# A change to a kernel

A Trainium2 kernel in raw Bass. Each change is traced through the code before it is run; then its result is given, and at the end why.

## The inputs

From the reference program:

~~~python
D_MODEL = 1024
BATCH = 1
SEQ = 256
DEPTH = 1
GRID_W = 64
CTX_LEN = 256
EPS = 1e-6
N_MOD = 6
SGU_WIDTH = 1024
SGU_CHUNK = 128
SGU_GROUPS = 8
SGU_GROUP_DIM = SGU_WIDTH // SGU_GROUPS
GLA_HEADS = 4
GLA_KEY_DIM = D_MODEL // 2
GLA_VAL_DIM = D_MODEL
GLA_HEAD_K = GLA_KEY_DIM // GLA_HEADS
GLA_HEAD_V = GLA_VAL_DIM // GLA_HEADS
GLA_RANK = 16
GLA_GATE_NORMALIZER = 16.0
GLA_CHUNK = 64
D_FF = 2816
CONV_K = 3
IN_SPLITS = (SGU_WIDTH, SGU_WIDTH, GLA_KEY_DIM, GLA_VAL_DIM, D_MODEL, D_MODEL, GLA_KEY_DIM, GLA_VAL_DIM, 2 * GLA_RANK)
D_IN = sum(IN_SPLITS)
OFF_KVG = sum(IN_SPLITS[:6])
DEPTH_2 = 2
N_MIXERS = 2
N_META = 16
GDN_HEADS = 8
GDN_HEAD_DIM = 128
GDN_WIDTH = GDN_HEADS * GDN_HEAD_DIM
GDN_CONV = 4
CHUNK = 64
META_PAD = (-N_META) % CHUNK
SC_WIDTH = D_MODEL
SC_CONV = 3
FFN_CONV = 3
N_LAYERS_A = (DEPTH_2 + 1) // 2
N_LAYERS_B = DEPTH_2 // 2
ALPHA = (2.0 * DEPTH_2) ** 0.25
BETA_INIT = (8.0 * DEPTH_2) ** -0.25
LN_EPS = 1e-5
RMS_EPS = 1e-6
L2_EPS = 1e-6
def setup_inputs(seed=0):
    out = dict(first_inputs(seed))
    for name, value in second_inputs(seed + 1).items():
        if name != "x":
            out[name + "_2"] = value
    return out
def setup_inputs(seed=0):
    import zlib
    import numpy as np
    out = dict(_drawn_inputs(seed))
    spreads = {}
    factors = {'c_ctx': 3.712,
     'b_ada': 4.296,
     'sgu_ln_g': 7.745,
     'sgu_ln_b': 64.0,
     'sgu_b': 3.903,
     'gla_b2': 8.0,
     'gla_norm_g': 4.202,
     'ffn_conv_b': 8.0,
     'a_norm_2': 22.965}
    for name, (base, spread) in spreads.items():
        noise = np.random.default_rng([zlib.crc32(name.encode()), seed]).standard_normal(out[name].shape)
        drawn = base * np.exp(spread * noise) if base else spread * noise
        out[name] = __import__('jax').numpy.asarray(drawn.astype(out[name].dtype))
    for name, factor in factors.items():
        out[name] = (out[name] * factor).astype(out[name].dtype)
    return out
~~~

## The kernel

This version passes the check below. Parts that the changes do not touch are left out, as marked.

~~~python
from contextlib import ExitStack
import numpy as np
import concourse.bass as bass
from concourse import mybir
F32 = mybir.dt.float32
F32R = mybir.dt.float32r
I32 = mybir.dt.int32
ALU = mybir.AluOpType
ACT = mybir.ActivationFunctionType
ds = bass.ds
P = 128
D = 1024
# ... lines 13 to 56 left out
def bass_two_blocks(nc, a, out):
    ctx = ExitStack()
    with ctx:
# ... lines 60 to 224 left out
        hi_ready, lo_ready, unit_used, banks_free = sems("hi_ready lo_ready unit_used banks_free")
# ... lines 226 to 304 left out
        def in_halves(i, p):
            return i == 0 and 4 <= p < KF - 2
# ... lines 307 to 503 left out
        def _(pe):
# ... lines 505 to 561 left out
            def up(i, n, ops, split, conv0=0, val0=0, norm=None):
# ... lines 563 to 583 left out
                def pair_of_tiles(pair, p, early=False):
# ... lines 585 to 589 left out
                    step = tile_in_halves if in_halves(i, p) else tile
# ... lines 591 to 1285 left out
        def _(act):
# ... lines 1287 to 1293 left out
            def round_unit(u, s):
                act.wait_ge(landed[s], u * 4 + 16 - 4 * s)
                fn(w_hi[:, s], w_raw[:, s], ACT.Copy).then_inc(hi_ready, 1)
            def lin(name, evac, its=None, after=None):
                u0 = UNIT0[name]
                with act.Fori(*(its or (0, TILES_OF[name] // 4))) as it:
                    for s in range(SLOTS):
# ... lines 1301 to 1303 left out
                        round_unit(it * 4 + (u0 + s + 4), s)
                        if after is not None:
                            after(it * 4 + s)
            def down(i, after, its=(0, 2)):
                u0 = UNIT0[f"down{i}"]
                with act.Fori(*its) as it:
                    for j in range(4):
                        for b in range(3):
                            n = 3 * j + b
                            act.wait_ge(unit_used, it * 12 + (u0 + n + 1))
                            round_unit(it * 12 + (u0 + n + 4), n % SLOTS)
                        if after is not None:
                            after(it * 4 + j)
            def down_end(i, after):
                u0 = UNIT0[f"down{i}"]
                for n in range(12, 24):
                    act.wait_ge(unit_used, u0 + n + 1)
                    if u0 + n + 4 < UNITS:
                        round_unit(u0 + n + 4, n % SLOTS)
# ... lines 1323 to 1371 left out
            round_unit(0, 0)
            mod_rows(2)
            round_unit(1, 1)
            modulated(1)
            round_unit(2, 2)
            mod_rows(3)
            round_unit(3, 3)
# ... lines 1379 to 1386 left out
            def units(name, evac, a_, b_):
                u0 = UNIT0[name]
                for u in range(a_, b_):
                    act.wait_ge(unit_used, u0 + u + 1)
                    evac(u, u % SLOTS)
                    round_unit(u0 + u + 4, u % SLOTS)
# ... lines 1393 to 1485 left out
            act.wait_ge(vs_var, 2)
            for n in range(2):
                fn(mv[:, n, 2:3], mv[:, n, 1:2], ACT.Sqrt, bias=eps6[:, 0:1]).then_inc(vs_std, 1)
            nc.scalar.preload_act_table(ACT.Gelu)
            units("w_u", evac_u, 0, 1)
            keys(1, (2, 3))
            units("w_u", evac_u, 1, 4)
            context_state(1)
            units("w_u", evac_u, 4, 8)
            nc.scalar.preload_act_table(ACT.Silu)
            units("w_r", evac_r, 0, 8)
            nc.scalar.preload_act_table(ACT.Sigmoid)
            act.wait_ge(sgu_done, 4)
            for b in range(4):
                act.wait_ge(o_done, b + 1)
                fn(osq[:].rearrange("p h v t -> p (h v) t")[:, b::4], banks[4 + b][:, :].rearrange("p (k t) -> p k t", k=2),
                   ACT.Square).then_inc(osq_ready, 1)
            split(S_GU, half1[0], gu, gated, 0)
            lin("w_ga", lambda t, s: fn(ga[:, ds(t, 1)], banks[s][:, 0:N1].unsqueeze(1), ACT.Sigmoid).then_inc(banks_free, 1))
            for b in range(2):
                act.wait_ge(oms_done, b + 1)
                fn(orstd[:, 2 * b:2 * b + 2], banks[b][:, :].rearrange("p (h t) -> p h t", h=2), ACT.Sqrt,
                   bias=eps6[:, 0:1]).then_inc(ostd_ready, 1)
                act.wait_ge(ostd_ready, b + 1)
                act.sem_inc(banks_free, 3 if b else 1)
            nc.scalar.preload_act_table(ACT.Sigmoid)
            lin("w_gb", lambda t, s: fn(gb[:, ds(t, 1)], banks[s][:, 0:N1].unsqueeze(1), ACT.Sigmoid).then_inc(banks_free, 1))
            for k in range(KD):
                act.wait_ge(ob_ready, k % 4 + 1)
                if k >= 4:
                    act.wait_ge(split_ready, 8 * S_O + k - 3)
                fn(half0[0][:, k], pair_bank(k), ACT.Copy, scale=column("gla_norm_g", k)).then_inc(split_hi, 1)
            lin("w_br_a", None)
            def round_merged(t):
                act.wait_ge(merged, t + 1)
                fn(half1[0][:, t], pair_bank(t), ACT.Copy).then_inc(split_hi, 1)
            u0 = UNIT0["w_br_b"]
            for t in range(KD):
                act.wait_ge(unit_used, u0 + t + 1)
                if t:
                    round_merged(t - 1)
                if t == KD - 1:
                    round_merged(t)
                round_unit(u0 + t + 4, t % SLOTS)
            nc.scalar.preload_act_table(ACT.Sqrt)
            fn(n_hi[:, :, N1:], mod[:, 0, 24:32].unsqueeze(2).broadcast_to([P, KD, 2]), ACT.Copy)
            u0, t0 = UNIT0["w_o"], TILE0["w_o"]
            for t in range(KD):
                act.wait_ge(unit_used, u0 + t + 1)
                round_unit(u0 + t + 4, t % SLOTS)
                act.wait_ge(banks_free, t0 + t + 5)
                fn(sq[:, t, 0:N1], new_x(t), ACT.Square).then_inc(sq_ready, 1)
                fn(x[:, t], new_x(t), ACT.Copy)
                fn(n_hi[:, t, 0:N1], new_x(t), ACT.Copy, scale=gain[:, 2, t:t + 1]).then_inc(split_hi, 1)
            root(RMS_F, N1, 0)
            act.wait_ge(unit_used, UNIT0["up0"] + 1)
            round_unit(UNIT0["up0"] + 4, 0)
            for k in range(KD):
                act.wait_ge(normed, k + 1)
                fn(half1[0][:, k], normed_in(k), ACT.Identity, bias=mod[:, 0, 24 + k:25 + k]).then_inc(split_hi, 1)
                if k == 2:
                    act.wait_ge(unit_used, UNIT0["up0"] + 2)
                    round_unit(UNIT0["up0"] + 5, 1)
            act.wait_ge(unit_used, UNIT0["up0"] + 3)
            round_unit(UNIT0["up0"] + 6, 2)
            def ffn(i, n, f, w_center, bias, first=0):
                u0, j0 = UNIT0[f"up{i}"], KF * i
                nc.scalar.preload_act_table(f)
                def centre(pair, p):
                    if p:
                        act.wait_ge(unit_used, pair * 2 + (u0 + 1))
                    else:
                        act.wait_ge(conv_scaled, 2)
                    if p >= 4:
                        act.wait_ge(act_done, pair + (j0 - 3))
                    if in_halves(i, p):
                        fn(half_sum[:, 0], banks[banks_of(p)[0]][:, N1:], ACT.Copy).then_inc(half_copied, 1)
                        round_unit(pair * 2 + (u0 + 4), 2 * (p % 2))
                        act.wait_ge(half_added, pair * 2 - 7)
                    kw = {"scale": pv[:, ds(pair + w_center, 1)]}
# ... lines 1566 to 1572 stand in the diff
                    fn(g_hi[:, ds(pair, 1), first:n], banks[banks_of(p)[1]][:, first:n].unsqueeze(1), ACT.Copy).then_inc(g_rounded, 1)
                def value(pair, p):
                    act.wait_ge(unit_used, pair * 2 + (u0 + 2))
                    if in_halves(i, p):
                        fn(half_sum[:, 1], banks[banks_of(p)[1]][:, N1:], ACT.Copy).then_inc(half_copied, 1)
                    round_unit(pair * 2 + (u0 + 5), 2 * (p % 2) + 1)
                def activate(pair, p):
                    act.wait_ge(conv_seq, convolved(i, pair) if p < KF - 1 else TAPS0[i] + TAPS[i] * KF)
                    fn(gbuf[:, p % 2, first:n], cbuf[:, p % 4, first:n], f).then_inc(act_done, 1)
                def step(pair, p):
                    centre(pair, p)
                    if p >= 2:
# ... lines 1585 to 1590 stand in the diff
                pairs(act, 4, KF, step)
                round_g(KF - 2, KF - 2)
                activate(KF - 1, KF - 1)
                round_g(KF - 1, KF - 1)
            ffn(0, N1, ACT.Gelu, PV["conv1_w"] + 4 * KF, PV["conv1_b"])
            nc.scalar.preload_act_table(ACT.Sqrt)
            down(0, square_after("down0"))
            root(RMS_END, N1, 0)
            act.wait_ge(gdn_in, 112)
            fn(wba_hi[:], wba[:], ACT.Copy).then_inc(wba_rounded, 1)
            act.wait_ge(stage_in, 80)
            split(S_H, whole2[0], h, normed, 8)
            u0, t0 = UNIT0["a_in"], TILE0["a_in"]
            def region(p):
                return ((kr, qr, vr)[p // HN])[:, p % HN]
            def tap3(p):
                act.wait_ge(unit_used, u0 + p + 1)
                if p == 16:
                    act.wait_ge(stage_done, DONE["hq"])
                w = PV["a_conv"] + 3 * 24 + A_ORDER[p]
                fn(region(p), banks[p % SLOTS][:, 0:N2], ACT.Copy, scale=pv[:, w:w + 1]).then_inc(conv_evac, 1)
            def gate(p):
                act.wait_ge(unit_used, u0 + p + 1)
                if p == 24:
                    act.wait_ge(stage_done, DONE["kt0"])
                    act.wait_ge(banks_free, t0 + 23 + 5)
                fn(sz[:, p - 24, Z0:], banks[p % SLOTS][:, Z0:N2], ACT.Silu).then_inc(banks_free, 1)
            def rounded(p):
                act.wait_ge(unit_used, u0 + p + 1)
                round_unit(u0 + p + 4, p % SLOTS)
            def activated(p):
                act.wait_ge(banks_free, t0 + p + 5)
                fn(region(p), region(p), ACT.Silu).then_inc(conv4_act, 1)
            def squared(p):
                act.wait_ge(conv4_act, p + 1)
                if p == HN:
                    act.wait_ge(stage_done, DONE["hk"])
                fn(ksq[:, p % HN], region(p), ACT.Square).then_inc(ksq_ready, 1)
            def prefill(c):
                cn = CHUNKS[c][1]
                fn(cb[c]["uu"][0:cn], ident[0:cn, 0:cn].unsqueeze(1).broadcast_to([cn, HN, cn]), ACT.Copy) \
                    .then_inc(uu_filled, 1)
            def decay(c, n):
                cn = CHUNKS[c][1]
                act.wait_ge(dd_ready, n)
                fn(cb[c]["dd"][0:cn], cb[c]["dd"][0:cn], ACT.Exp).then_inc(dd_exp, 1)
            def product_out(c, n):
                cn = CHUNKS[c][1]
                for i, ((heads, src), b) in enumerate(zip(heads_in(f"kk{c}", cn, cn), BANKS[f"kk{c}"])):
                    act.wait_ge(mt_scaled, n + i)
                    fn(cb[c]["mt"][0:cn, heads], src, ACT.Copy).then_inc(mt_ready, 1)
                    act.wait_ge(mt_ready, n + i)
                    act.sem_inc(taken[b], 1)
            def out_half(name, dst, cols, rows, i=0, ready=None, **kw):
                act.wait_ge(stage_done, DONE[name])
                b = BANKS[name][i]
                heads, src = heads_in(name, cols, rows)[i]
                ins = fn(dst[0:rows, heads], src, ACT.Copy, **kw)
                ins.then_inc(taken[b], 1)
                if ready is not None:
                    act.wait_ge(taken[b], TURN[name, b] + 1)
                    act.sem_inc(ready, 1)
            def flipped(name, c, dst):
                cn = CHUNKS[c][1]
                out_half(name, cb[c][dst], cn, cn)
            nc.scalar.preload_act_table_set("natural_log_exp_and_others")
            tap3(0)
            act.wait_ge(gdn_in, 112)
            act.wait_ge(stage_done, DONE["ba"])
            fn(tok[:, 0], banks[5][32:32 + HN, 0:N2], ACT.Copy)
            link(fn(tok[:, 5], banks[5][0:HN, 0:N2], ACT.Abs, bias=hb[:, 1:2]))
            act.sem_inc(abs_ready, 1)
            link(fn(tok[:, 5], tok[:, 5], ACT.Exp, scale=-1.0))
            fn(hb[:, 2:3], hb[:, 0:1], ACT.Exp)
            fn(tok[:, 5], tok[:, 5], ACT.Ln, bias=1.0).then_inc(log1p_ready, 1)
            rounded(0)
            tap3(1)
            rounded(1)
            for lv in range(1, LOG2P):
                b = 4 if lv <= 4 else 7
# ... lines 1671 to 1867 left out
            def before_norm(i, name, units, split, late, shifts=None):
                j, u0, tk = i - LN0, UNIT0[name], slice(LN_FROM[i - LN0], N2)
                saved = [0]
                def rounds(t, first, last):
                    for u in range(u0 + units * t + first, u0 + units * t + last):
                        act.wait_ge(unit_used, u + 1)
                        round_unit(u + 4, u % SLOTS)
# ... lines 1875 to 1927 left out
            def ffn_normed(i, norm, conv0, val0, w_center):
                u0, j0, q0 = UNIT0[f"up{i}"], KF * i, scaled_before(i)
                def columns(pair, p):
# ... lines 1931 to 1934 left out
                    round_unit(pair * 2 + (u0 + 4), 2 * (p % 2))
# ... lines 1936 to 1945 left out
                def value(pair, p):
                    act.wait_ge(unit_used, pair * 2 + (u0 + 2))
                    fn(cols[:, p % 4, 2:4], banks[banks_of(p)[1]][:, N2:N2W], ACT.Copy).then_inc(cols_ready, 1)
                    round_unit(pair * 2 + (u0 + 5), 2 * (p % 2) + 1)
# ... lines 1950 to 1996 left out
            def cx_columns(p, half):
# ... lines 1998 to 2000 left out
                round_unit(u + 4, u % SLOTS)
# ... lines 2002 to 2014 left out
            for t in range(KD):
                act.wait_ge(unit_used, u0 + t + 1)
                fn(cols[:, t % 4, 0:2], banks[t % SLOTS][:, N2:N2W], ACT.Copy).then_inc(cols_ready, 1)
                round_unit(u0 + t + 4, t % SLOTS)
# ... lines 2019 to 2027 left out
            for u in range(u0, u0 + 12):
                act.wait_ge(unit_used, u + 1)
                round_unit(u + 4, u % SLOTS)
# ... lines 2031 to 2042 left out
        def _(dve):
# ... lines 2044 to 2385 left out
            def ffn(i, n, taps, first=0):
# ... lines 2387 to 2405 left out
                def step(pair, p):
                    seq = first_half(i, pair - 1)
                    if in_halves(i, p):
# ... lines 2409 to 2425 left out
                    if in_halves(i, p):
# ... lines 2427 to 3163 left out
~~~

## The check

Each version is built for the chip and then run in the instruction-level simulator with its race detector on. The run must end, and the outputs must be finite and agree with the reference within bounds. A version can fail by a data race, a semaphore race, a deadlock, NaN or inf, wrong values, a read of memory that it has not written, or a refusal by the build. The simulator fills memory that was never written with NaN and refuses most reads of bytes that still belong to an earlier tile.

## Change 1, to the kernel above

~~~diff
--- before.py
+++ after.py
@@ -1566,7 +1566,7 @@
                     if bias is not None:
                         kw["bias"] = pv[:, ds(pair + bias, 1)]
                     fn(cbuf[:, p % 4, first:n], banks[banks_of(p)[0]][:, first:n], ACT.Identity, **kw).then_inc(centre_done, 1)
-                    if p > 1 and not in_halves(i, p):
+                    if p > 2 and not in_halves(i, p):
                         round_unit(pair * 2 + (u0 + 4), 2 * (p % 2))
                 def round_g(pair, p):
                     act.wait_ge(glu_done, pair + (j0 + 1))
@@ -1585,6 +1585,8 @@
                         round_g(pair - 2, p - 2)
                     if p >= 1:
                         value(pair, p)
+                        if p == 1:
+                            round_unit(u0 + 8, 0)
                         activate(pair - 1, p - 1)
                 for p in range(4):
                     step(p, p)
~~~

### Trace

1. Hunk 1, in `centre`: the guard of `round_unit(pair * 2 + (u0 + 4), 2 * (p % 2))` goes from `p > 1` to `p > 2`. It touches `w_raw` slot 0, `w_hi` slot 0, `landed[0]` and `hi_ready` at p = 2. Hunk 2, in `step`: at p == 1, between `value` and `activate`, `round_unit(u0 + 8, 0)` is added, on the same slot and the same semaphores.

2. What does the removed call round? At p = 2, pair = 2, the unit is 2*2 + u0 + 4 = u0+8 and the slot is 2*(2%2) = 0. The added call names unit u0+8 and slot 0. The unit is therefore rounded once, neither lost nor doubled.

3. Does the order of `hi_ready` increments hold? Before the ffn, u0+4, u0+5 and u0+6 are rounded into slots 0, 1 and 2. `value(1, 1)` then rounds 1*2 + u0 + 5 = u0+7 into slot 3. The new call follows with u0+8. At p = 2, `centre` skips, and `value(2, 2)` rounds u0+9 into slot 1. At p = 3, `centre` gives 6 + 4 = u0+10 in slot 2. The sequence is u0+4 through u0+10 with no gap, as before. Counts on `hi_ready` stay matched to units, and one engine makes these increments.

4. The middle and the end: for i = 0, `in_halves` is true from p = 4 to KF-3, and those trips round inside the halves branch. That branch is unchanged, and so are trips KF-2 and KF-1, whose p exceeds 2. The only `ffn` call shown on this engine has i = 0.

5. Which wait protects the write of `w_hi` slot 0? The slot holds unit u0+4 until the tensor engine has consumed it. The code's pattern is `act.wait_ge(unit_used, u0 + u + 1)` followed by `round_unit(u0 + u + 4, ...)`: unit n+4 is written after `unit_used` reaches n+1. For u0+8 the predecessor is u0+4, so the level needed is u0+5.

6. Old placement: `centre(2, 2)` starts with `act.wait_ge(unit_used, pair * 2 + (u0 + 1))`, which is u0+5. That exactly covers the write.

7. New placement: the waits already passed are `centre(1, 1)` at 2 + u0 + 1 = u0+3 and `value(1, 1)` at 2 + u0 + 2 = u0+4. Level u0+4 says units u0 to u0+3 are finished. It does not say that u0+4, in slot 0, is finished. The u0+5 wait now comes after the write, in `centre(2, 2)`.

8. Can the wait inside `round_unit` supply the order? It is `act.wait_ge(landed[s], u * 4 + 16 - 4 * s)`, for u0+8 and s = 0 the value 4*(u0+8)+16. It reports arrival of the raw weights in `w_raw[:, 0]`. Refilling `w_raw` needs the earlier raw data to have been read for its rounded and remainder parts, not that the matmuls on `w_hi` are done. The lines that issue the loads are left out, so any further wait there is not visible; no printed line makes `landed` depend on unit u0+4 being used.

9. Do other waits between help? `value(1, 1)` contributes the wait on `landed[3]` for u0+7, another slot. `centre` at p = 1 adds no `act_done` wait, since p < 4. `activate(0, 0)` waits on `conv_seq` for pair 0, but comes after the new call, and pair 0 does not involve unit u0+4 anyway. None names the gate tile of pair 2.

10. Does the tensor engine wait on something this engine does later, so that the two are ordered the other way or lock up? Unit u0+4 was announced through `hi_ready` before the ffn started. The new call waits only on a load, so no cycle appears in the printed lines. The matmuls of u0+4 read `w_hi[:, 0]` while the scalar engine can write it. The Trainium skill's overview page says engines run in parallel and synchronise only through semaphores, so nothing keeps these apart.

11. Operand legality is unchanged: the same Copy from `w_raw` to `w_hi`, both already used so. No space changes.

12. Weighing: counts and landing thresholds are sound; the lost guard is `unit_used` >= u0+5 before slot 0 is overwritten. The forecast is an unordered write and read of `w_hi` slot 0 between the scalar and tensor engines, reported before any wrong value is compared. The remaining doubt lies in the unprinted load issue.

Verdict before the run: it fails with a data race (chance of passing: 9 in 100).

### Result

The version failed with a data race.

~~~text
RaceCondition: Single-core race (core 0)
WRITE(w_hi_50) without proper synchronization with prior op READ(w_hi_50) which is PE instruction #2209, but this WRITE is only synchronized with PE instructions through #2208.
Prior Instruction I-3258 :  PE Matmult out=[dt.float32@bank4_set:[[512, 128], [1, 256]]] in=[dt.float32r@a_parts_52_set+7936:[[8192, 128], [1, 256]], dt.float32r@w_hi_50_set+896:[[4096, 128], [1, 128]]] start_tensor_calc=False stop_tensor_calc=True tile_size=(128, 128) tile_position=(0, 0)  update:S[unit_used]++1
Current Instruction I-10090 : ACT Activation wait:S[landed0]>=368 out=[dt.float32r@w_hi_50_set:[[4096, 128], [1, 1024]]] in=[dt.float32@w_raw_49_set:[[4096, 128], [1, 1024]], 0, 1, 0] func=ActivationFunctionType.Copy  update:S[hi_ready]++1
~~~

## Trying a fix

Step 7 found it: `landed0` >= 368 gives unit 88, so `u0` is 80, and `round_unit(u0 + 8, 0)` can overwrite slot 0 before unit 84's last read, PE #2209, is finished. It needs `unit_used` >= `u0 + 5`, waited for after `activate`, so that activation is not held back.

~~~diff
--- before.py
+++ after.py
@@ -1586,7 +1586,8 @@
                     if p >= 1:
                         value(pair, p)
+                        activate(pair - 1, p - 1)
                         if p == 1:
+                            act.wait_ge(unit_used, u0 + 5)
                             round_unit(u0 + 8, 0)
-                        activate(pair - 1, p - 1)
                 for p in range(4):
                     step(p, p)
~~~

The added wait covers unit u0+4's last matmul, which increments `unit_used`, so the write of `w_hi` slot 0 is ordered. The rounding still precedes `centre(2, 2)`, and `hi_ready` keeps its order. A deadlock is the new risk, but the next step waits for the same level anyway, with `activate(0, 0)` already issued. What remains is a left-out load or vector line that needs `centre(2, 2)` before unit u0+8 lands, which is unlikely. Chance of passing: 93 in 100.

The patched version passed the check.

The pass confirms that `act.wait_ge(unit_used, u0 + 5)` closes the reported race and that no deadlock follows in the simulator; the patched version was not run on a chip. The patch cures the fault. It gives up the place between `value` and `activate`: unit u0+8 is rounded after `activate(0, 0)`, though still before `centre(2, 2)`. The try's doubt about loads and vector lines rested on left-out code.

## Why change 1 failed

In the code's `round_unit` pattern, unit n+4 replaces unit n in its slot after `unit_used` reaches n+1, as in `units`: `act.wait_ge(unit_used, u0 + u + 1)`, then `round_unit(u0 + u + 4, u % SLOTS)`. Before the change the wait at the head of `centre(2, 2)` protected the call. The Trainium skill's architecture page calls unsynchronised access a real hazard, so a chip may multiply by overwritten weights (not run).

The trace in hindsight. The forecast was right, by the true cause. Step 7 decided it, and its count stands, as do those of steps 2 and 8. Step 8 rested partly on the left-out load lines. The result settles its doubt: no unseen wait reaches the last matmul of the old unit. The patched version passed with the level that step 5 asks for.

To carry over. When a refill of a shared weight slot is moved earlier, recount the consumer level that the waits before its new place have reached; a wait for the new data's arrival does not by itself show that the old occupant's last matmul is finished; it does so only where the load was itself ordered after that matmul.
